# Scratch slots for the value evacuation, and the order and PSUM placement of the last head's seven-product projection

A Trainium2 kernel in Tile, reviewed for correctness before it was run.

## The reference

~~~python
import jax, jax.numpy as jnp
from jax import lax
import numpy as np
D_MODEL = 2048
BATCH = 1
SEQ = 512
DEPTH = 1
D_MIX = D_MODEL
ROPE_THETA = 10000.0
RMS_EPS = 1e-6
NEG_INF = -1e30
TINY = 1e-30
Q_BLOCK = 128
WIDTH_A = D_MIX // 2
HEAD_DIM_A = 128
N_HEADS_A = WIDTH_A // HEAD_DIM_A
N_KV_A = 2
GROUP_A = N_HEADS_A // N_KV_A
KV_A = N_KV_A * HEAD_DIM_A
CMP_BLOCK = 32
CMP_STRIDE = 16
CMP_HIDDEN = 256
SEL_BLOCK = 64
SEL_TOPK = 16
SEL_Q_CHUNK = 32
WIN_A = 512
FORCE_SCORE = 1e4
WIDTH_B = D_MIX - WIDTH_A
HEAD_DIM_B = 64
N_HEADS_B = WIDTH_B // HEAD_DIM_B
N_KV_B = 2
GROUP_B = N_HEADS_B // N_KV_B
KV_B = N_KV_B * HEAD_DIM_B
WIN_B = 128
IN_SIZES = (WIDTH_A, KV_A, KV_A, KV_A, KV_A, KV_A, KV_A, WIDTH_A, 3 * N_HEADS_A,
            WIDTH_B, KV_B, KV_B, WIDTH_B)
D_IN = 2 * WIDTH_A + 6 * KV_A + 3 * N_HEADS_A + 2 * WIDTH_B + 2 * KV_B
kernel_name = 'nsa_swa_sink_hybrid_block'
def _rmsnorm(x, g):
    xf = x.astype(jnp.float32)
    y = xf * lax.rsqrt(jnp.mean(xf * xf, axis=-1, keepdims=True) + RMS_EPS)
    return (y * g.astype(jnp.float32)).astype(x.dtype)
def _heads(t, n, d):
    return t.reshape(t.shape[0], t.shape[1], n, d)
def _rope(x):
    S, d = x.shape[1], x.shape[-1]
    inv = ROPE_THETA ** (-jnp.arange(0, d, 2, dtype=jnp.float32) / d)
    ang = jnp.arange(S, dtype=jnp.float32)[:, None] * inv[None, :]
    cos = jnp.cos(ang)[None, :, None, :]
    sin = jnp.sin(ang)[None, :, None, :]
    xf = x.astype(jnp.float32)
    x1, x2 = xf[..., : d // 2], xf[..., d // 2:]
    return jnp.concatenate([x1 * cos - x2 * sin, x2 * cos + x1 * sin], axis=-1).astype(x.dtype)
def _masked_softmax(s, mask, sink=None):
    s = jnp.where(mask, s.astype(jnp.float32), NEG_INF)
    m = jnp.max(s, axis=-1, keepdims=True)
    if sink is not None:
        m = jnp.maximum(m, sink)
    e = jnp.where(mask, jnp.exp(s - m), 0.0)
    denom = jnp.sum(e, axis=-1, keepdims=True)
    if sink is not None:
        denom = denom + jnp.exp(sink - m)
    return e / jnp.maximum(denom, TINY)
def _compress(kv, pos_emb, w1, w2):
    B, S, Hkv, D = kv.shape
    n_c = (S - CMP_BLOCK) // CMP_STRIDE + 1
    idx = jnp.arange(n_c)[:, None] * CMP_STRIDE + jnp.arange(CMP_BLOCK)[None, :]
    blocks = kv[:, idx] + pos_emb[None, None, :, None, :].astype(kv.dtype)
    flat = blocks.transpose(0, 1, 3, 2, 4).reshape(B, n_c, Hkv, CMP_BLOCK * D)
    return jax.nn.silu(flat @ w1) @ w2
def _compressed_attention(q, kc, vc):
    S, D = q.shape[1], q.shape[-1]
    n_c = kc.shape[1]
    s = jnp.einsum('bskgd,bckd->bkgsc', q, kc) * (D ** -0.5)
    ends = jnp.arange(n_c) * CMP_STRIDE + CMP_BLOCK - 1
    mask = ends[None, :] <= jnp.arange(S)[:, None]
    p = _masked_softmax(s, mask)
    o = jnp.einsum('bkgsc,bckd->bskgd', p.astype(vc.dtype), vc)
    return o, p
def _select_blocks(p_cmp, S):
    n_c = p_cmp.shape[-1]
    n_sel = S // SEL_BLOCK
    c_start = np.arange(n_c) * CMP_STRIDE
    j_start = np.arange(n_sel) * SEL_BLOCK
    overlap = (c_start[:, None] < j_start[None, :] + SEL_BLOCK) & (c_start[:, None] + CMP_BLOCK > j_start[None, :])
    p_sel = jnp.einsum('bkgsc,cj->bksj', p_cmp, jnp.asarray(overlap, jnp.float32))
    t = jnp.arange(S)[:, None]
    j = jnp.arange(n_sel)[None, :]
    cur = t // SEL_BLOCK
    forced = (j == 0) | (j == cur) | (j == cur - 1)
    valid = j * SEL_BLOCK <= t
    score = jnp.where(forced, FORCE_SCORE, jnp.where(valid, p_sel, -1.0))
    _, idx = lax.top_k(score, min(SEL_TOPK, n_sel))
    return idx
def _selected_attention(q, k, v, idx):
    B, S, Hkv, G, D = q.shape
    K = idx.shape[-1]
    n_sel = S // SEL_BLOCK
    n_ch = S // SEL_Q_CHUNK
    kb = k.reshape(B, n_sel, SEL_BLOCK, Hkv, D).transpose(0, 3, 1, 2, 4)
    vb = v.reshape(B, n_sel, SEL_BLOCK, Hkv, D).transpose(0, 3, 1, 2, 4)
    gather = jax.vmap(jax.vmap(lambda blocks, i: blocks[i]))
    scale = D ** -0.5
    def chunk_fn(args):
        qc, ic, tc = args
        kg = gather(kb, ic)
        vg = gather(vb, ic)
        s = jnp.einsum('bckgd,bkcnld->bkgcnl', qc, kg) * scale
        tok = ic[..., None] * SEL_BLOCK + jnp.arange(SEL_BLOCK)
        mask = (tok <= tc[None, None, :, None, None])[:, :, None]
        C = qc.shape[1]
        p = _masked_softmax(s.reshape(B, Hkv, G, C, K * SEL_BLOCK), mask.reshape(B, Hkv, 1, C, K * SEL_BLOCK))
        p = p.reshape(B, Hkv, G, C, K, SEL_BLOCK)
        return jnp.einsum('bkgcnl,bkcnld->bckgd', p.astype(vg.dtype), vg)
    qs = jnp.moveaxis(q.reshape(B, n_ch, SEL_Q_CHUNK, Hkv, G, D), 1, 0)
    ids = jnp.moveaxis(idx.reshape(B, Hkv, n_ch, SEL_Q_CHUNK, K), 2, 0)
    ts = jnp.arange(S).reshape(n_ch, SEL_Q_CHUNK)
    o = lax.map(chunk_fn, (qs, ids, ts))
    return jnp.moveaxis(o, 0, 1).reshape(B, S, Hkv, G, D)
def _banded_attention(q, k, v, window, sink=None):
    B, S, Hkv, G, D = q.shape
    nq = S // Q_BLOCK
    kv_len = window + Q_BLOCK
    pad = ((0, 0), (window, 0), (0, 0), (0, 0))
    idx = jnp.arange(nq)[:, None] * Q_BLOCK + jnp.arange(kv_len)[None, :]
    kb = jnp.pad(k, pad)[:, idx]
    vb = jnp.pad(v, pad)[:, idx]
    qb = q.reshape(B, nq, Q_BLOCK, Hkv, G, D)
    s = jnp.einsum('bnqkgd,bnjkd->bnkgqj', qb, kb) * (D ** -0.5)
    key_pos = idx - window
    q_pos = jnp.arange(S).reshape(nq, Q_BLOCK)
    diff = q_pos[:, :, None] - key_pos[:, None, :]
    mask = ((diff >= 0) & (diff < window) & (key_pos[:, None, :] >= 0))[None, :, None, None]
    sink_b = None if sink is None else sink.astype(jnp.float32)[None, None, :, :, None, None]
    p = _masked_softmax(s, mask, sink_b)
    o = jnp.einsum('bnkgqj,bnjkd->bnqkgd', p.astype(vb.dtype), vb)
    return o.reshape(B, S, Hkv, G, D)
def setup_inputs(seed: int = 0) -> dict:
    key = jax.random.key(seed)
    ks = jax.random.split(key, 12)
    def nrm(k, shape, scale):
        return jax.random.normal(k, shape, jnp.float32) * scale
    flat_in = CMP_BLOCK * HEAD_DIM_A
    return {
        'x': nrm(ks[0], (BATCH, SEQ, D_MODEL), 1.0),
        'w_in': nrm(ks[1], (DEPTH, D_MODEL, D_IN), D_MODEL ** -0.5),
        'cmp_k_w1': nrm(ks[2], (DEPTH, flat_in, CMP_HIDDEN), flat_in ** -0.5),
        'cmp_k_w2': nrm(ks[3], (DEPTH, CMP_HIDDEN, HEAD_DIM_A), CMP_HIDDEN ** -0.5),
        'cmp_v_w1': nrm(ks[4], (DEPTH, flat_in, CMP_HIDDEN), flat_in ** -0.5),
        'cmp_v_w2': nrm(ks[5], (DEPTH, CMP_HIDDEN, HEAD_DIM_A), CMP_HIDDEN ** -0.5),
        'cmp_k_pos': nrm(ks[6], (DEPTH, CMP_BLOCK, HEAD_DIM_A), 0.1),
        'cmp_v_pos': nrm(ks[7], (DEPTH, CMP_BLOCK, HEAD_DIM_A), 0.1),
        'sinks': nrm(ks[8], (DEPTH, N_HEADS_B), 1.0),
        'w_out': nrm(ks[9], (DEPTH, D_MIX, D_MODEL), D_MIX ** -0.5),
        'norm_g': 1.0 + nrm(ks[10], (DEPTH, D_MODEL), 0.01),
        'final_g': 1.0 + nrm(ks[11], (D_MODEL,), 0.01),
    }
def reference(x, w_in, cmp_k_w1, cmp_k_w2, cmp_v_w1, cmp_v_w2, cmp_k_pos, cmp_v_pos, sinks, w_out, norm_g, final_g):
    B, S, _ = x.shape
    offsets = np.cumsum(IN_SIZES)[:-1].tolist()
    for l in range(DEPTH):
        h = _rmsnorm(x, norm_g[l])
        proj = h @ w_in[l]
        (qa, kca, vca, ksa, vsa, kwa, vwa, za, ga,
         qb, kb, vb, zb) = jnp.split(proj, offsets, axis=-1)
        qa = _rope(_heads(qa, N_HEADS_A, HEAD_DIM_A)).reshape(B, S, N_KV_A, GROUP_A, HEAD_DIM_A)
        kc = _compress(_rope(_heads(kca, N_KV_A, HEAD_DIM_A)), cmp_k_pos[l], cmp_k_w1[l], cmp_k_w2[l])
        vc = _compress(_heads(vca, N_KV_A, HEAD_DIM_A), cmp_v_pos[l], cmp_v_w1[l], cmp_v_w2[l])
        o_cmp, p_cmp = _compressed_attention(qa, kc, vc)
        sel_idx = _select_blocks(p_cmp, S)
        o_sel = _selected_attention(qa, _rope(_heads(ksa, N_KV_A, HEAD_DIM_A)), _heads(vsa, N_KV_A, HEAD_DIM_A), sel_idx)
        o_win = _banded_attention(qa, _rope(_heads(kwa, N_KV_A, HEAD_DIM_A)), _heads(vwa, N_KV_A, HEAD_DIM_A), WIN_A)
        gates = jax.nn.sigmoid(ga.astype(jnp.float32)).reshape(B, S, N_KV_A, GROUP_A, 3).astype(x.dtype)
        o_a = gates[..., 0:1] * o_cmp + gates[..., 1:2] * o_sel + gates[..., 2:3] * o_win
        y_a = o_a.reshape(B, S, WIDTH_A) * jax.nn.silu(za)
        qb = _rope(_heads(qb, N_HEADS_B, HEAD_DIM_B)).reshape(B, S, N_KV_B, GROUP_B, HEAD_DIM_B)
        o_b = _banded_attention(qb, _rope(_heads(kb, N_KV_B, HEAD_DIM_B)), _heads(vb, N_KV_B, HEAD_DIM_B),
                                WIN_B, sink=sinks[l].reshape(N_KV_B, GROUP_B))
        y_b = o_b.reshape(B, S, WIDTH_B) * jax.nn.silu(zb)
        x = x + jnp.concatenate([y_a, y_b], axis=-1) @ w_out[l]
    return _rmsnorm(x, final_g)
_drawn_inputs = setup_inputs
def setup_inputs(seed=0):
    import zlib
    import numpy as np
    out = dict(_drawn_inputs(seed))
    spreads = {}
    factors = {'cmp_k_w1': 2.782,
     'cmp_k_w2': 2.803,
     'cmp_k_pos': 8.0,
     'cmp_v_pos': 12.824,
     'sinks': 36.586,
     'norm_g': 8.0,
     'final_g': 33.758}
    for name, (base, spread) in spreads.items():
        noise = np.random.default_rng([zlib.crc32(name.encode()), seed]).standard_normal(out[name].shape)
        drawn = base * np.exp(spread * noise) if base else spread * noise
        out[name] = __import__('jax').numpy.asarray(drawn.astype(out[name].dtype))
    for name, factor in factors.items():
        out[name] = (out[name] * factor).astype(out[name].dtype)
    return out
~~~

## The kernel before

This version deadlocked:

~~~text
DeadlockException: Deadlock detected!
Tile yp0_7510 (needed by I-7511, InstDMACopy from kernel.py::809) is waiting for a slot of tag 'yp0' (without tag= or offset=, a tile's tag is its name) of pool 'yp' (bufs=1); all of that tag's slots are held by pu0_591.
Tile yp1_7513 (needed by I-7514, InstDMACopy from kernel.py::809) is waiting for a slot of tag 'yp1' (without tag= or offset=, a tile's tag is its name) of pool 'yp' (bufs=1); all of that tag's slots are held by pu1_592.
Tile yp2_7516 (needed by I-7517, InstDMACopy from kernel.py::809) is waiting for a slot of tag 'yp2' (without tag= or offset=, a tile's tag is its name) of pool 'yp' (bufs=1); all of that tag's slots are held by pu2_593.
Tile yp3_7519 (needed by I-7520, InstDMACopy from kernel.py::809) is waiting for a slot of tag 'yp3' (without tag= or offset=, a tile's tag is its name) of pool 'yp' (bufs=1); all of that tag's slots are held by pu3_594.
Tile raw_4488 (needed by I-4489, InstDMACopy from kernel.py::478) is waiting for a slot of tag 'raw1' of pool 'wp' (bufs=1); all of that tag's slots are held by raw_4274.
Tile vt_3978 (needed by I-3979, InstActivation from kernel.py::438) is waiting for a slot of tag 't1' of pool 'wk' (bufs=1); all of that tag's slots are held by t1_3930.
Tile raw_4523 (needed by I-4524, InstDMACopy from kernel.py::478) is waiting for a slot of tag 'raw0' of pool 'wp' (bufs=1); all of that tag's slots are held by raw_4226.
[cut]
~~~

Parts that the change does not touch are left out, as marked.

~~~python
from contextlib import ExitStack, contextmanager
import numpy as np
import concourse.bass as bass
import concourse.tile as tile
from concourse import mybir
from concourse.masks import make_identity
from concourse._compat import with_exitstack
F32 = mybir.dt.float32
F32R = mybir.dt.float32r
AF = mybir.ActivationFunctionType
ALU = mybir.AluOpType
AX = mybir.AxisListType
PSUM = bass.MemoryType.PSUM
P = 128
S = 512
D = 2048
KT = D // P
NQ = S // P
EPS = 1e-6
TINY = 1e-30
NEG = -1e30
SCALE_A = 128 ** -0.5
SCALE_B = 64 ** -0.5
CMP = 32
MOVING, EVEN, STILL = 0, 16, 32
WARM = 40
TAB_W = 512 + NQ * CMP + 256
@with_exitstack
def hybrid_block(ctx, tc, xT, xtm, w0, wv0, wv1, wz, wq, wo0, wos, cw1, cw2, cpos, e2, rope, tabs, sinks, gT, fg, out):
    nc = tc.nc
    pe, act, dve, pool = nc.tensor, nc.scalar, nc.vector, nc.gpsimd
    def sb(name, bufs=1, side=None):
        return tc.tile_pool(name=name, bufs=bufs, side=side)
    const = ctx.enter_context(sb("const"))
    wp = ctx.enter_context(sb("wp", bufs=3))
    ident = const.tile([P, P], F32, name="ident")
    make_identity(nc, ident)
    tab = const.tile([P, TAB_W], F32, name="tab")
# ... lines 39 to 41 left out
    small = const.tile([P, 8], F32, name="small")
    rstd, eps = small[:, 0:NQ], small[:, NQ:NQ + 1]
    rstdb = const.tile([P, S], F32, name="rstdb")
    gates = const.tile([P, NQ, 24], F32, name="gates")
    gt = const.tile([P, KT + 1], F32, name="gt")
# ... lines 47 to 57 left out
    def weights(tag):
        return (wk if tag == "raw3" else wp).tile([P, 1024], F32, name="raw", tag=tag, bufs=1)
# ... lines 60 to 62 left out
    def words(place):
        return [wp.tile([P, 1088], F32R, name=nm, tag=nm)[:, place:place + 1024] for nm in ("whi", "wlo")]
    def load_unit(src, width, rawp=None, opening=False, place=EVEN):
        rw = rawp.tile([P, 1024], F32, name="raw", tag="raw") if rawp else raw()
# ... lines 67 to 76 left out
    edge.tile([P, 8], F32, name="edge")
# ... lines 78 to 80 left out
    xh = xpool.tile([P, KT, S], F32R, name="xh")
    xl = xpool.tile([P, KT, S], F32R, name="xl")
    cosA = xpool.tile([P, S], F32, name="cosA")
    sinA = xpool.tile([P, S], F32, name="sinA")
    cosB, sinB = cosA, sinA
    qf = xstack.enter_context(sb("qf", side="right"))
    recent = {}
    def mm3(ps, ah, al, bh, bl, first, last, go_on=False):
        pe.matmul(ps, ah, bh, start=first, stop=False, skip_group_check=go_on)
        pe.matmul(ps, ah, bl, start=False, stop=False, skip_group_check=go_on)
        recent["mm"] = pe.matmul(ps, al, bh, start=False, stop=last, skip_group_check=go_on).ins
    def rope_mul(t1, t2, ps, cos, sin):
        dve.tensor_tensor(out=t1, in0=ps, in1=cos, op=ALU.mult)
        dve.tensor_tensor(out=t2[0:64], in0=ps[64:128], in1=sin[64:128], op=ALU.mult)
        last["rope"] = dve.tensor_tensor(out=t2[64:128], in0=ps[0:64], in1=sin[0:64], op=ALU.mult).ins
        return t1, t2
    p0 = ExitStack()
    s0 = p0.enter_context(sb("s0"))
    s0b = p0.enter_context(sb("s0b", bufs=2))
    psp = ctx.enter_context(tc.tile_pool(name="psp", bufs=2, space=PSUM, side="right"))
    ps0 = p0.enter_context(tc.tile_pool(name="ps0", bufs=1, space=PSUM))
    def tmp(name):
        return s0b.tile([P, S], F32, name=name, tag="tmp", bufs=5)
    def load_x(k):
        xr = tmp("xr")
        if k == 0:
            nc.sync.dma_start(gt, gT)
        nc.sync.dma_start(xr, xT[:, k, :])
        last["xh"] = act.activation(xh[:, k, :], xr, AF.Copy, scale=gt[:, k:k + 1]).ins
        return xr
    def split_x(k, xr):
        dve.scalar_tensor_tensor(out=xl[:, k, :], in0=xr, scalar=gt[:, k:k + 1], in1=xh[:, k, :].bitcast(F32),
                                 op0=ALU.mult, op1=ALU.subtract)
        if k == 0:
            with tc.issue_after(last["xh"]):
                act.activation(sqa, xr, AF.Square)
        else:
            sq = s0b.tile([P, S], F32, name="sq", tag="sq", bufs=1)
            with tc.issue_after(last["xh"]):
                act.activation(sq, xr, AF.Square)
            pool.tensor_tensor(out=sqa, in0=sqa, in1=sq, op=ALU.add)
    def bank(i):
        if i >= 6:
            return psp.tile([P, 512], F32, name="pj", tag="pj")
        return ps0.tile([P, 512], F32, name=f"bank{i}", tag=f"bank{i}")
    sqa = s0.tile([P, S], F32, name="sqa", tag="sqa")
    ones = s0.tile([P, P], F32, name="ones")
    dve.memset(ones, 1.0)
    still = s0.tile([P, P], mybir.dt.bfloat16, name="still")
    dve.memset(still, 0.0)
    idle = bank(0)
    for i in range(WARM):
        pe.matmul(idle[:, 0:P], still, still, start=True, stop=True)
    acc0 = [bank(i) for i in (4, 2, 5, 3)]
    for k in range(KT):
        if k == 0:
            hi, lo = load_unit(w0[:, 0, 0:512], 512, opening=True)
            xr = load_x(k)
        else:
            xr = load_x(k)
            hi, lo = load_unit(w0[:, k // 2, (k % 2) * 512:(k % 2) * 512 + 512], 512)
        split_x(k, xr)
        for i in range(4):
            o = i * P
            mm3(acc0[i], hi[:, o:o + P], lo[:, o:o + P], xh[:, k, :], xl[:, k, :], k == 0, k == KT - 1)
    psr = bank(6)
    pe.matmul(psr, ones, sqa, start=True, stop=True)
    psc = bank(7)
    for t in range(NQ):
        pe.matmul(psc[:, t:t + 1], sqa[:, t * P:(t + 1) * P], ones[:, 0:1], start=True, stop=True)
    act.activation(rstdb, psr, AF.Sqrt, bias=eps, scale=1.0 / D)
    act.activation(rstd, psc[:, 0:NQ], AF.Sqrt, bias=eps, scale=1.0 / D)
    dve.reciprocal(rstdb, rstdb)
    dve.reciprocal(rstd, rstd)
# ... lines 155 to 159 left out
    p0.close()
    H0, H1 = slice(0, 256), slice(256, 512)
    even = [x.rearrange("p (m e) s -> p e m s", e=2)[:, 0, :, 0:256].bitcast(F32) for x in (xh, xl)]
    pu = [yp.tile([P, 4, 256], F32R, name=f"pu{j}", tag=f"yp{j}") for j in range(8)]
    qw = [qf.tile([P, 8, 256], F32R, name=f"qw{e}") for e in range(2)]
    xf = {}
    for m in range(8):
# ... lines 167 to 169 left out
        xf["q", m] = (qw[0][:, m], qw[1][:, m])
        for nm, k, hs in (("12", 2 * m + 1, H0), ("21", 2 * m, H1), ("22", 2 * m + 1, H1), ("w", 2 * m, H0)):
            xf[nm, m] = (xh[:, k, hs], xl[:, k, hs])
    def proj(src, parity=None, jobs=None):
        ps = psp.tile([P, S], F32, name="pj", tag="pj")
# ... lines 175 to 188 left out
    def z_evac(ps):
        zr = wk.tile([P, S], F32, name="zr", tag="t2", bufs=1)
        st = wk.tile([P, S], F32, name="st", tag="st")
        dve.tensor_tensor(out=zr, in0=ps, in1=rstdb, op=ALU.mult)
        act.activation(st, zr, AF.Tanh, scale=0.5)
        dve.scalar_tensor_tensor(out=st, in0=st, scalar=1.0, in1=zr, op0=ALU.add, op1=ALU.mult)
        return st
    def q_rope(ps, cos, sin, t1=None):
        if t1 is None:
            t1 = wk.tile([P, S], F32, name="t1", tag="t1", bufs=1)
        t2 = wk.tile([P, S], F32, name="t2", tag="t2", bufs=1)
        rope_mul(t1, t2, ps, cos, sin)
        pool.tensor_tensor(out=t1, in0=t1, in1=t2, op=ALU.add)
        return t1
    def q_evac(ps, cos, sin):
        return q_split(q_rope(ps, cos, sin))
    def q_split(t1, engine=pool):
        qh = wk.tile([P, S], F32R, name="qh", tag="qh", bufs=1)
        ql = wk.tile([P, S], F32R, name="ql", tag="ql", bufs=1)
        last["qh"] = act.activation(qh, t1, AF.Copy).ins
        engine.tensor_tensor(out=ql, in0=t1, in1=qh.bitcast(F32), op=ALU.subtract)
        return qh, ql
    def y_pair(j):
        pair = yp.tile([P, 2, S], F32, name=f"yp{j}", tag=f"yp{j}")
# ... lines 213 to 219 left out
    pst = psB.enter_context(tc.tile_pool(name="pstB", bufs=2, space=PSUM, side="left"))
    psob = psB.enter_context(tc.tile_pool(name="psob", bufs=1, space=PSUM, side="left"))
    psb = ExitStack()
    pssb = psb.enter_context(tc.tile_pool(name="pssB", bufs=2, space=PSUM, side="right"))
    wks = ctx.enter_context(ExitStack())
    wk = wks.enter_context(sb("wk", bufs=2))
    wk.tile([P, 32], F32, name="space", tag="space", bufs=1)
# ... lines 227 to 229 left out
    def split_pt(tp):
        ph = wk.tile([P, S], F32R, name="ph", tag="ph")
        pl = wk.tile([P, S], F32R, name="pl", tag="pl")
        act.activation(ph, tp, AF.Copy)
        dve.tensor_tensor(out=pl, in0=tp, in1=ph.bitcast(F32), op=ALU.subtract)
        return ph, pl
    vbf = wb.tile([P, NQ, P], F32, name="vbf")
    sk = wb.tile([P, 5, 16], F32, name="sk")
    nc.sync.dma_start(sk[:, 0, :], sinks)
    act.activation(sk[:, 1, :], sk[:, 0, :], AF.Copy, scale=-1.0)
    KBH = wb.tile([P, 2, S], F32R, name="KBH")
    KBL = wb.tile([P, 2, S], F32R, name="KBL")
    VB = wb.tile([P, NQ, 2, P], F32R, name="VB")
    def build_k(t1, g):
        kd = wb.tile([P, S], F32, name="kd", tag="kd")
        for half in range(2):
            for v in range(2):
                d = half * 64 + v * 32
                r = half * 64 + g * 32
                if g:
                    act.activation(kd[d:d + 32], t1[r:r + 32], AF.Copy)
                else:
                    with tc.issue_after(last["rope"]):
                        dve.tensor_copy(kd[d:d + 32], t1[r:r + 32])
        act.activation(KBH[:, g, :], kd, AF.Copy)
        pool.tensor_tensor(out=KBL[:, g, :], in0=kd, in1=KBH[:, g, :].bitcast(F32), op=ALU.subtract)
# ... lines 256 to 259 left out
    def qb_evac(ps, i):
        t1 = q_rope(ps, cosB, sinB)
        if i % 2:
            both = wk.tile([P, 2, S], F32R, name="qs", tag="raw3", bufs=1)
            where = [both[:, v, :] for v in range(2)]
        else:
            where = [wk.tile([P, S], F32R, name="qs", tag=f"q{w}", bufs=1) for w in "hl"]
        q2 = []
        for v in range(2):
            qs = where[v]
            act.activation(qs, t1, AF.Copy)
            for half in range(2):
                r = half * 64 + v * 32
                d = half * 64 + 32 - v * 32
                dve.tensor_tensor(out=qs[d:d + 32], in0=t1[r:r + 32], in1=qs[r:r + 32].bitcast(F32), op=ALU.subtract)
            q2.append(qs)
        return q2
    def softmax_b(i, q2):
# ... lines 278 to 281 left out
        for part in range(2):
            sums = wk.tile([P, 3, 2, 2], F32, name="sums", tag="sums")
            mn, dn, ex = sums[:, 0], sums[:, 1], sums[:, 2]
            for e in range(2):
                qt = 2 * part + e
                tt = wb.tile([P, 2, 256], F32, name="ttb", tag="ttb", bufs=6)
# ... lines 288 to 290 left out
                sp = pssb.tile([P, 2, 256], F32, name="spb", tag="spb")
                for v in range(2):
                    pe.matmul(sp[:, v, :], q2[v][:, qs], KBH[:, g, ko:ko + 256], start=v == 0, stop=False)
                    pe.matmul(sp[:, v, :], q2[v][:, qs], KBL[:, g, ko:ko + 256], start=False, stop=v == 1)
                n = 256 if qt else 128
                for v in range(2):
# ... lines 297 to 315 left out
    def attn_b(i, tts, st):
        g = i // 4
        op = psob.tile([P, 2, S], F32, name="opb", tag="opb")
        for kt in (0, 2, 3, 1):
            tp = pst.tile([P, S], F32, name="tp", tag="tp")
# ... lines 321 to 328 left out
            if nsl == 2:
                ph, pl = split_pt(tp)
                for v in range(2):
                    es = slice(v * 256, v * 256 + 256)
                    pe.matmul(oc[:, v], VB[:, kt, g, :], ph[:, es], start=kt == 0, stop=False)
                    pe.matmul(oc[:, v], VB[:, kt, g, :], pl[:, es], start=False, stop=kt == 1)
            else:
                pd = wk.tile([P, 256], F32, name="pd", tag="pd", bufs=1)
                act.activation(pd, tp[:, 0:256], AF.Copy)
                for v in range(2):
                    pe.matmul(oc[0:64, v], vbf[:, kt, g * 64:g * 64 + 64], pd[:, v * P:v * P + P], start=False, stop=False)
        ob = wb.tile([P, S], F32, name="ob", tag="ob")
        for v in range(2):
# ... lines 342 to 345 left out
    def rows(m):
        if m < 6:
            xr = rb.tile([P, 2, S], F32, name="rows", tag="rows")
        else:
            xr = wk.tile([P, 2, S], F32, name="rows", tag="raw3", bufs=1)
        with tc.issue_after(last["dma"]):
            nc.sync.dma_start(xr, xT[:, 2 * m:2 * m + 2, :])
        return xr
    def build(m, xr):
        two = wb.tile([P, 2, 256], F32, name="wf", tag="kd") if m < 6 else \
            wk.tile([P, 2, 256], F32, name="wf", tag="t1", bufs=1)
        words = [xf[nm, m] for nm in "puq"] + [[two[:, e].bitcast(F32R) for e in range(2)]]
        ge, go = [gt[:, 2 * m + e:2 * m + e + 1] for e in range(2)]
        a11, a21, a12, a22 = xr[:, 0, H0], xr[:, 0, H1], xr[:, 1, H0], xr[:, 1, H1]
        with tc.issue_after(last["lo"]), tc.issue_after(last["hi"]):
            act.activation(xr[:, 1, :], xr[:, 1, :], AF.Copy, scale=go)
            dve.tensor_tensor(out=a21, in0=a11, in1=a21, op=ALU.subtract)
            dve.scalar_tensor_tensor(out=a11, in0=a11, scalar=ge, in1=a12, op0=ALU.mult, op1=ALU.subtract)
            dve.scalar_tensor_tensor(out=a12, in0=a21, scalar=ge, in1=a12, op0=ALU.mult, op1=ALU.subtract)
            dve.tensor_tensor(out=a22, in0=a22, in1=a12, op=ALU.add)
            for (hi, lo), src, scale in zip(words, (a11, a12, a21, a22), (1.0, -1.0, ge, 1.0)):
                act.activation(hi, src, AF.Copy, scale=scale)
                dve.scalar_tensor_tensor(out=lo, in0=src, scalar=scale, in1=hi.bitcast(F32), op0=ALU.mult,
                                         op1=ALU.subtract)
        with tc.issue_after(last["dma"]):
            nc.sync.dma_start(wd.rearrange("e p m c -> p e m c")[:, :, m], two)
    def tok_chunk(wsrc, ks, width, accs, u, shared):
        hi, lo = load_unit(wsrc[:, u], ks * width, place=MOVING)
        for j in range(ks):
            k = ks * u + j
            for t in range(NQ):
                ts = slice(t * P, (t + 1) * P)
                mm3(accs[t][:, 0:width], xh[:, k, ts], xl[:, k, ts], hi[:, j * width:(j + 1) * width],
# ... lines 379 to 381 left out
    kb1 = wk.tile([P, S], F32, name="kb1", tag="xr", bufs=1)
# ... lines 383 to 385 left out
    vt = wk.tile([P, S], F32, name="vt", tag="t1", bufs=1)
    dve.tensor_tensor(out=vt, in0=acc0[1], in1=rstdb, op=ALU.mult)
    tp = pst.tile([P, S], F32, name="tp", tag="tp")
    for t in range(NQ):
        pe.transpose(tp[:, t * P:t * P + P], vt[:, t * P:t * P + P], ident)
    act.activation(vbf.rearrange("p a b -> p (a b)"), tp, AF.Copy)
    build_v()
    sts = [z_evac(acc0[3])]
    qn = qb_evac(q1, 1)
    sts.append(z_evac(z1))
    xr = None
    for i in range(8):
        tts = softmax_b(i, q2)
# ... lines 399 to 401 left out
        if 0 < i < 7:
            xr = rows(i - 1)
            sts.append(z_evac(proj(wz[8 + i + 1])))
        if i + 2 < 8:
# ... lines 406 to 412 left out
            kc = [proj(wz[16]), proj(wz[17])]
        elif i:
            build(i - 1, xr)
        if i < 7:
            attn_b(i, tts, sts[i])
        else:
            with tc.issue_after(recent["mm"]):
                attn_b(i, tts, sts[i])
    wbs.close()
    psB.close()
    psb.close()
    kvstack = xstack.enter_context(ExitStack())
    kv = kvstack.enter_context(sb("kvA", side="right"))
    KH = kv.tile([P, CMP + 1056], F32R, name="KH")[:, 0:CMP + 1024]
    KL = kv.tile([P, CMP + 1056], F32R, name="KL")[:, 0:CMP + 1024]
    VH, VL = [kv.tile([P, NQ, 2, P], F32R, name=f"V{e}") for e in "HL"]
    VF = kv.tile([P, 2, 2, 256], F32, name="VF")
    VC = [kv.tile([P, P], F32R, name=f"VC{g}") for g in range(2)]
    pps = ExitStack()
    pp = pps.enter_context(sb("pp"))
    def v_evac(w, accs):
        other = [wk.tile([P, NQ, P], F32R, name="v1", tag=tag, bufs=1) for tag in ("xr", "t2")]
        vts = []
        for t in range(NQ):
            vt = VF[:, t // 2, w, :] if t % 2 else wk.tile([P, 256], F32, name="vt", tag="pcr", bufs=1) if t else wk.tile([P, 256], F32, name="vt", tag="t1", bufs=1)
            act.activation(vt, accs[t][:, 0:256], AF.Copy, scale=rstd[:, t:t + 1])
            vts.append(vt)
        for t, vt in enumerate(vts):
            for g, (h, l) in enumerate(((VH[:, t, w], VL[:, t, w]), (other[0][:, t], other[1][:, t]))):
                vg = vt[:, g * P:g * P + P]
                act.activation(h, vg, AF.Copy)
                pool.tensor_tensor(out=l, in0=vg, in1=h.bitcast(F32), op=ALU.subtract)
        for e in range(2):
            pool.dma_start(Vd[e, :, :, w], other[e].bitcast(F32))
    ps1s = ExitStack()
    ps1 = ps1s.enter_context(tc.tile_pool(name="ps1", bufs=1, space=PSUM, side="left"))
    def bank(i):
        return ps1.tile([P, S], F32, name=f"bank{i}", tag=f"bank{i}")
    cw2s = pp.tile([P, 2, 2, P], F32, name="cw2s")
    nc.sync.dma_start(cw2s, cw2)
    E2 = pp.tile([P, 64], F32, name="E2")
    nc.sync.dma_start(E2, e2)
    pos = pp.tile([P, 2, 32], F32, name="pos")
    nc.sync.dma_start(pos, cpos)
    posw = pp.tile([P, 2, 32, 2], F32R, name="posw")
    act.activation(posw[:, :, :, 0], pos, AF.Copy)
    dve.tensor_tensor(out=posw[:, :, :, 1], in0=pos, in1=posw[:, :, :, 0].bitcast(F32), op=ALU.subtract)
    kvts = [pp.tile([P, 2, 16, 33], F32, name=f"kvt{b}", tag=f"kvt{b}") for b in range(2)]
    for b in range(2):
        dve.memset(kvts[b][:, :, :, 32:33], 0.0)
    def split(hi, lo, src):
        act.activation(hi, src, AF.Copy)
        last["lo"] = dve.tensor_tensor(out=lo, in0=src, in1=hi.bitcast(F32), op=ALU.subtract).ins
    def unit(raw):
        hi, lo = words(STILL)
        split(hi, lo, raw)
        return hi, lo
    def prod(bank, u, op, new):
        for m in range(8):
            cs = slice(m * P, m * P + P)
# ... lines 473 to 482 left out
    def seven(i, early=(), done=None, hooks=None, extra=None, final=False):
# ... lines 484 to 492 left out
        pa, pb = [psp.tile([P, S], F32, name="pj", tag="pj") for e in range(2)]
        qv = wk.tile([P, S], F32, name="t1", tag="t1", bufs=1)
        zr = wk.tile([P, S], F32, name="zr", tag="xr", bufs=1)
        d, jj = qv[:, H1], zr[:, H0]
        x1 = load(c1, 3)
        u0 = unit(x1)
        x2 = load(c2, 0)
        u3 = unit(x2)
        x4 = load(c4, 2)
        if extra:
            sm = extra()
            last["dma"] = nc.sync.dma_start(sm, src[0]).ins
            pool.dma_start(sm, src[2], accum_op=ALU.add)
            pool.dma_start(x4, src[3], accum_op=ALU.add)
        else:
            sm = x2
            with ExitStack() as behind:
                if "jj" in last:
                    behind.enter_context(tc.issue_after(last["jj"]))
                plus(x2, x2, x4)
        prod(pb[:, H0], u0, "22", True)
        act.activation(d, pb[:, H0], AF.Copy, scale=-1.0)
        run(hooks, "22")
        x3 = load(c3, 1)
        prod(pa[:, H0], u3, "p", True)
        plus(d, d, pa[:, H0])
        run(hooks, "p")
        if not final:
            u2 = unit(x3)
            prod(pb[:, H0], u2, "21", False)
            act.activation(zr[:, H1], pb[:, H0], AF.Copy)
            plus(jj, d, zr[:, H1])
            run(hooks, "21")
        u4 = unit(sm)
        if not extra:
            plus(x4, x4, x1)
        plus(sm, sm, x1)
        prod(pa[:, H0], u4, "12", False)
        act.activation(qv[:, H0], pa[:, H0], AF.Copy)
        plus(jj, d if final else jj, qv[:, H0], ALU.subtract)
        run(hooks, "12")
        u1 = unit(x4)
        prod(pa[:, H1], u1, "w", True)
        plus(d, d, pa[:, H1])
        run(hooks, "w")
        u5 = unit(sm)
        plus(sm, sm, x3)
        prod(pb[:, H1], u5, "u", True)
        last["u"] = recent["mm"]
        plus(d, d, pb[:, H1])
        first = done(qv)
        run(hooks, "u")
        if final:
            with tc.issue_after(last["u"]):
                u2 = unit(x3)
                prod(pb[:, H0], u2, "21", False)
            act.activation(zr[:, H1], pb[:, H0], AF.Copy)
            plus(jj, jj, zr[:, H1])
        u6 = unit(sm)
        prod(pb[:, H1], u6, "q", False)
        last["jj"] = plus(jj, jj, pb[:, H1])
        run(hooks, "q")
        return first, zr
    def turn(v, out=None, engine=None):
        t2 = wk.tile([P, S], F32, name="t2", tag="t2", bufs=1)
        for a, b in ((0, 64), (64, 0)):
            dve.tensor_tensor(out=t2[a:a + 64], in0=v[b:b + 64], in1=sinA[b:b + 64], op=ALU.mult)
        dve.tensor_tensor(out=v, in0=v, in1=cosA, op=ALU.mult)
        if out is None:
            (engine or dve).tensor_tensor(out=v, in0=v, in1=t2, op=ALU.add)
        else:
            dve.tensor_tensor(out=out, in0=by_block(v), in1=by_block(t2), op=ALU.add)
    def by_block(v):
        return v.rearrange("p (b j) -> p j b", j=16)
    def pair(h, hooks=None):
        def q_done(qv):
            turn(qv, engine=pool if h < 7 else dve)
            return q_split(qv, pool if h < 7 else dve)
        qq, zr = seven(2 + h, done=q_done, hooks=hooks, final=h == 7)
        last["jj"] = dve.tensor_tensor(out=zr, in0=zr, in1=rstdb, op=ALU.mult).ins
        st = wk.tile([P, S], F32, name="st", tag="st")
        act.activation(st, zr, AF.Tanh, scale=0.5)
        dve.scalar_tensor_tensor(out=st, in0=st, scalar=1.0, in1=zr, op0=ALU.add, op1=ALU.mult)
        return qq, st
    def compress_unit(b, u, acc):
        F = wk.tile([P, 4, P], F32R, name="F", tag=("ph", "pl")[u % 2])
# ... lines 579 to 588 left out
        for half in range(2):
            n = half if u % 2 else 2
            r = wk.tile([P, S], F32, name="cw", tag="st") if n == 2 else \
                wk.tile([P, S], F32, name="cw", tag=("qh", "ql")[n], bufs=1)
# ... lines 593 to 595 left out
        for j in range(4):
            cs = slice(j * 256, j * 256 + 256)
            pe.matmul(acc[:, 0:256], F[:, j], wh[:, cs], start=u == 0 and j == 0, stop=False)
            pe.matmul(acc[:, 0:256], F[:, j], wl[:, cs], start=False, stop=u == 7 and j == 3)
    def compress_sum(acc):
        a1 = wk.tile([P, 256], F32, name="a1", tag="pd", bufs=1)
        act.activation(a1, acc[:, 0:256], AF.Copy)
        return a1
    def compress_hidden(a1, hp):
        for i in range(2):
            pe.matmul(hp[:, i * 64:i * 64 + 64], a1[:, i * P:(i + 1) * P], E2, start=True, stop=True)
        th = pp.tile([P, P], F32, name="th0", tag="th0")
        act.activation(th, hp[:, 0:P], AF.Tanh, scale=0.5)
        sl = pp.tile([P, 2, 64], F32, name="sl", tag="sl")
# ... lines 610 to 612 left out
    def compressed_keys(acc):
# ... lines 614 to 617 left out
        kct = pp.tile([P, 64], F32, name="kct")
        act.activation(kct, kcp[:, 0:64], AF.Copy, scale=0.5)
        k1 = pp.tile([P, 2, CMP], F32R, name="k1w")
# ... lines 621 to 626 left out
    def compressed_values(acc):
        sl = compress_hidden(acc, bank(4))
        for g in range(2):
            sr = wk.tile([P, 2, 4, 32], F32, name="sr", tag="pcr", bufs=1)
# ... lines 631 to 636 left out
            vc = wk.tile([P, P], F32, name="vc", tag="pd", bufs=1)
# ... lines 638 to 642 left out
    def key_words(v, g, w):
        views = [k[:, CMP:].rearrange("p (t w c) -> p w t c", w=2, c=P)[:, w] for k in (KH, KL)]
        if g:
            tiles = [wk.tile([P, S], F32R, name="k1", tag="ph"), wk.tile([P, S], F32R, name="k1", tag="pl")]
# ... lines 647 to 654 left out
    def fifth():
        return pp.tile([P, 1056], F32, name="raw5", tag="kvt0")[:, 0:1024]
    def keys(g, hooks, early=()):
        def one(v):
            turn(v)
            key_words(v, g, 0)
        zr = seven(1 - g, early, done=one, hooks=hooks, extra=fifth)[1]
        def other():
            turn(zr)
            key_words(zr, g, 1)
        return other
    def values(v, g):
        dve.tensor_tensor(out=kvts[1][:, g, :, 0:32], in0=by_block(v), in1=by_block(rstdb), op=ALU.mult)
    def units(b, us):
        return [lambda u=u: compress_unit(b, u, cacc[b]) for u in us]
    def turned(ps, out):
        t1, t2 = rope_mul(wk.tile([P, S], F32, name="t1", tag="t1", bufs=1), wk.tile([P, S], F32, name="t2", tag="t2", bufs=1),
                          ps, cosA, sinA)
        dve.tensor_tensor(out=out, in0=by_block(t1), in1=by_block(t2), op=ALU.add)
    banks6 = [bank(e) for e in range(6)]
    vacc = [banks6[0:4], [banks6[4 + t // 2][:, t % 2 * 256:t % 2 * 256 + 256] for t in range(NQ)]]
    for g in range(2):
        turned(kc[g], kvts[0][:, g, :, 0:32])
    for g in range(2):
        values(proj(wz[18 + g]), g)
    cacc = [psp.tile([P, S], F32, name="pj", tag="pj") for e in range(2)]
    xr = rows(6)
    for u in range(4):
        tok_chunk(wv1, 4, 256, vacc[1], u, True)
        for n in (2 * u, 2 * u + 1):
            compress_unit(0, n, cacc[0])
        if u == 0:
            build(6, xr)
            xr = rows(7)
        if u == 2:
            build(7, xr)
    for u in range(8):
        tok_chunk(wv0, 2, 280, vacc[0], u, False)
        compress_unit(1, u, cacc[1])
        if u == 0:
# ... lines 695 to 697 left out
    def gate_evac():
        for t in range(NQ):
            dve.tensor_scalar(gates[:, t, :], vacc[0][t][:, 256:280], rstd[:, t:t + 1], None, op0=ALU.mult)
        act.activation(gates, gates, AF.Tanh, scale=0.5)
# ... lines 702 to 704 left out
    early = [load_quarter(wq[0], c, quarter) for c, quarter in zip(tags, (3, 0, 2, 1))]
    with tc.issue_after(last["lo"]):
        for ms in (slice(0, 4), slice(4, 8)):
            for e in range(2):
                pool.dma_start(even[e][:, ms], wd[e, :, ms])
    csum = compress_sum(cacc[1])
    other = keys(1, {"22": [gate_evac, lambda: v_evac(0, vacc[0])], "p": [lambda: compressed_values(csum)]}, early)
    other = keys(0, {"22": [other]})
    pps.close()
    ps1s.close()
    psl = ctx.enter_context(ExitStack())
    pst = psl.enter_context(tc.tile_pool(name="pst", bufs=2, space=PSUM, side="left"))
    pso = psl.enter_context(tc.tile_pool(name="pso", bufs=1, space=PSUM, side="left"))
    sA = ExitStack()
    pss = sA.enter_context(tc.tile_pool(name="pssA", bufs=1, space=PSUM, side="right"))
    wa = sA.enter_context(sb("wa"))
    wa.tile([P, 16], F32, name="space")
    def attn_a(h, qh, ql, st):
        g = h // 4
        op = pso.tile([P, S], F32, name="op", tag="op")
        tc_ = wa.tile([P, NQ, CMP], F32, name="tc_", tag="tc_")
        pc = wa.tile([P, NQ, 4, CMP], F32, name="pc", tag="pc")
        for pair in range(2):
            tt = wa.tile([P, 1792 if pair else 768], F32, name=f"tt{pair}", tag=f"tt{pair}")
            sums = wk.tile([P, 2, 2, 3], F32, name="sums", tag="sums")
# ... lines 730 to 732 left out
            for i in range(2):
                qt = 2 * pair + i
                n = (qt + 1) * P
                sp = pss.tile([P, 1536], F32, name="sp", tag="sp")
# ... lines 737 to 741 left out
                qs = slice(qt * P, (qt + 1) * P)
                for pi, (qq, kk) in enumerate(((qh, KH), (qh, KL), (ql, KH))):
                    for (a, b, ko) in groups:
                        pe.matmul(sp[:, a:b], qq[:, qs], kk[:, ko:ko + b - a], start=pi == 0, stop=pi == 2)
# ... lines 746 to 774 left out
            for bi in range(0, len(blocks), 2):
                tp = pst.tile([P, S], F32, name="tp", tag="tp")
                for e in range(2):
                    w, kt = blocks[bi + e]
                    for i in range(2):
                        pe.transpose(tp[:, e * 256 + i * P:e * 256 + i * P + P],
                                     views[2 * i + w][2][:, kt * P:(kt + 1) * P], ident)
                ph, pl = split_pt(tp)
                for e in range(2):
                    w, kt = blocks[bi + e]
                    es = slice(e * 256, e * 256 + 256)
                    pe.matmul(oc, VH[:, kt, w, :], ph[:, es], start=first, stop=False)
                    pe.matmul(oc, VH[:, kt, w, :], pl[:, es], start=False, stop=False)
                    pe.matmul(oc, VL[:, kt, w, :], ph[:, es], start=False, stop=False)
                    first = False
            tp = pst.tile([P, S], F32, name="tp", tag="tp")
            for w in range(2):
# ... lines 792 to 795 left out
            pd = wk.tile([P, 256], F32, name="pd", tag="pd", bufs=1)
            pcr = wk.tile([P, 256], F32R, name="pcr", tag="pcr", bufs=1)
            act.activation(pcr, tp[:, 256:512], AF.Copy)
            act.activation(pd, tp[:, 0:256], AF.Copy)
            dve.tensor_tensor(out=pcr[64:128], in0=tp[64:128, 256:512], in1=pcr[64:128].bitcast(F32), op=ALU.subtract)
            pe.matmul(oc, VC[g], pcr, start=False, stop=False)
            for w in range(2):
                pe.matmul(oc[:, P:256], VF[:, pair, w, g * P:g * P + P], pd[:, w * P:w * P + P], start=False, stop=(w == 1 and pair == 1))
        finish(8 + h, op, st)
    def y_back(j):
# ... lines 806 to 809 left out
    for h in range(8):
        qq, st = pair(h, {"22": [other]} if h == 0 else {})
        if h == 7:
            for j in range(8):
# ... lines 814 to 823 left out
    yh = [so1.tile([P, S], F32R, name=f"yh{f}") for f in range(16)]
    yl = [so1.tile([P, S], F32R, name=f"yl{f}") for f in range(16)]
    psf1 = ctx.enter_context(tc.tile_pool(name="psf1", bufs=2, space=PSUM, side="right"))
# ... lines 827 to 830 left out
    xs0 = [so.tile([P, 2, 512], F32, name=f"xs0{T}") for T in range(2)]
    ssq = so.tile([P, NQ, 6], F32, name="ssq")
    dve.memset(ssq[:, :, 0:1], EPS)
    rs2 = so.tile([P, NQ, 2], F32, name="rs2")
# ... lines 835 to 842 left out
    cmb.tile([P, 48], F32, name="space")
    def p_words(place):
        return [cmb.tile([P, 2112], F32R, name=f"p{e}", tag=f"p{e}")[:, place:place + 2048] for e in "hl"]
    pq = [p.rearrange("p (m c) -> p m c", c=256) for p in p_words(16)]
    cmb.tile([P, 16], F32, name="space2")
    def combos(m):
        f1, f2 = 2 * m, 2 * m + 1
        a11, a21, a12, a22 = yt[f1][:, H0], yt[f1][:, H1], yt[f2][:, H0], yt[f2][:, H1]
        dve.tensor_tensor(out=a21, in0=a11, in1=a21, op=ALU.subtract)
        dve.tensor_tensor(out=a11, in0=a11, in1=a12, op=ALU.subtract)
        dve.tensor_tensor(out=a12, in0=a12, in1=a21, op=ALU.subtract)
        dve.tensor_tensor(out=a22, in0=a22, in1=a12, op=ALU.subtract)
        for nm, src in (("p", a11), ("u", a12), ("q", a21)):
            if nm == "p":
                hi, lo = pq[0][:, m], pq[1][:, m]
            else:
                hi = cmb.tile([P, 256], F32R, name=f"{nm}h{m}")
                lo = cmb.tile([P, 256], F32R, name=f"{nm}l{m}")
            split_to(hi, lo, src)
            ops[nm, m] = (hi, lo)
        ops["12", m] = (yh[f2][:, H0], yl[f2][:, H0])
        ops["21", m] = (yh[f1][:, H1], yl[f1][:, H1])
        ops["22", m] = (yh[f2][:, H1], yl[f2][:, H1])
        ops["w", m] = (yh[f1][:, H0], yl[f1][:, H0])
    @contextmanager
    def in_turn():
        with ExitStack() as st:
            for e in ("hi", "lo"):
                kind = last[e].engine
                st.enter_context(tc.issue_after(next(i for i in reversed(nc.cur_bb.bb.instructions)
                                                     if i.engine == kind)))
            yield
    def square(dst, src):
        w = src.shape[-1]
        sq = so.tile([P, S], F32, name="sq", tag="sq")
        act.activation(sq[:, 0:w], src, AF.Square, scale=D ** -0.5, accum_out=dst)
    xs = [xs0]
    def times_g(n, t):
        v = xs[n][t // 2][:, t % 2, :]
        with tc.issue_after(last["lo"]):
            dve.tensor_tensor(out=v, in0=v, in1=fgt[n // 2][:, (n % 2) * 512:(n % 2) * 512 + 512], op=ALU.mult)
    def pre_norm(t, k):
# ... lines 885 to 900 left out
    def inverse(t):
        dve.reciprocal(rs2[:, t, 1:2], rs2[:, t, 1:2])
    with tc.issue_after(last["qh"]):
        for f in range(16):
            split_y(f)
    psl.close()
    psf2 = ctx.enter_context(tc.tile_pool(name="psf2", bufs=4, space=PSUM, side="left"))
    def banks(n):
        if n % 2 == 0:
            return [psf1.tile([P, S], F32, name="oa", tag="oa") for t in range(2)] + \
                   [psp.tile([P, S], F32, name="pj", tag="pj") for t in range(2)]
        return [psf2.tile([P, S], F32, name="oa", tag="oa") for t in range(4)]
    def quarter_banks(from_pool, tag):
        two = [from_pool.tile([P, S], F32, name=tag, tag=tag) for e in range(2)]
        return [two[t // 2][:, t % 2 * 256:t % 2 * 256 + 256] for t in range(NQ)]
    acc = [quarter_banks(psp, "pj"), quarter_banks(psf1, "oa")]
    for c, u, ms in ((0, 0, ()), (0, 1, ()), (1, 0, (0,)), (1, 1, (1, 2)), (0, 2, (3,)), (0, 3, (4,)), (1, 2, (5, 6)),
                     (1, 3, (7,))):
        hi, lo = load_unit(wo0[:, c, u], 1024)
        for j in range(4):
            f = 4 * u + j
            ws = slice(j * 256, j * 256 + 256)
            for t in range(NQ):
                ts = slice(t * P, (t + 1) * P)
                mm3(acc[c][t], yh[f][:, ts], yl[f][:, ts], hi[:, ws], lo[:, ws], f == 0 and t % 2 == 0,
# ... lines 926 to 928 left out
    for T in range(2):
        with tc.issue_after(last["dma"]):
            nc.sync.dma_start(xs0[T], xtm[:, 2 * T:2 * T + 2, 0:512])
    for t in range(NQ):
        v = xs0[t // 2][:, t % 2, :]
        for c in range(2):
# ... lines 935 to 939 left out
    def late(k):
        return yp.tile([P, 2, S], F32, name=f"late{k}", tag=f"yp{k}")
# ... lines 942 to 948 left out
    for n in range(1, 4):
# ... lines 950 to 954 left out
        def scratch():
            return so.tile([P, 2, 256], F32, name="e", tag="e", bufs=3)
# ... lines 957 to 969 left out
        def rw():
            return wr.tile([P, 1024], F32, name="rw", tag="rw", bufs=2)
        def chain():
            return wr.tile([P, 1024], F32, name="ch", tag="ch", bufs=2)
# ... lines 974 to 1042 left out
        else:
            r12 = [load(raw(), 1, g) for g in range(2)]
            bat = [ba, as_pair(psf1.tile([P, S], F32, name="oa", tag="oa"))]
            bxt = [bx, as_pair(psf1.tile([P, S], F32, name="oa", tag="oa"))]
            bct = [bc, as_pair(psp.tile([P, S], F32, name="pj", tag="pj"))]
            b2 = as_pair(psp.tile([P, S], F32, name="pj", tag="pj"))
# ... lines 1049 to 1165 left out
def kernel(**inputs):
# ... lines 1167 to 1181 left out
    e2 = np.tile(np.eye(64, dtype=np.float32), (2, 1))
# ... lines 1183 to 1210 left out
    args = [nc.dram_tensor(k, v.shape, _mybir.dt.from_np(v.dtype), kind="ExternalInput").ap() for k, v in arrays.items()]
    out = nc.dram_tensor("out_0", (P, NQ, D), F32, kind="ExternalOutput").ap()
# ... lines 1213 to 1218 left out
~~~

## The change

The value evacuation that runs inside the first key projection takes its temporaries from slots that projection does not hold: `ph`/`pl` for the second group's words and `qh`/`ql` for the even token blocks. The earlier evacuation of the other width keeps `xr`, `t2`, `t1` and `pcr`. In the last seven-product projection, the "22" product is copied to SBUF as soon as it is ready. The "21" product then runs last, in a fresh accumulation in the other bank, and is added in SBUF, so that the buffers of the "q" operands come free sooner.

~~~diff
--- before.py
+++ after.py
@@ -430,12 +430,12 @@
     VC = [kv.tile([P, P], F32R, name=f"VC{g}") for g in range(2)]
     pps = ExitStack()
     pp = pps.enter_context(sb("pp"))
     def v_evac(w, accs):
-        other = [wk.tile([P, NQ, P], F32R, name="v1", tag=tag, bufs=1) for tag in ("xr", "t2")]
+        other = [wk.tile([P, NQ, P], F32R, name="v1", tag=tag, bufs=1 + (w == 0)) for tag in (("ph", "pl"), ("xr", "t2"))[w]]
         vts = []
         for t in range(NQ):
-            vt = VF[:, t // 2, w, :] if t % 2 else wk.tile([P, 256], F32, name="vt", tag="pcr", bufs=1) if t else wk.tile([P, 256], F32, name="vt", tag="t1", bufs=1)
+            vt = VF[:, t // 2, w, :] if t % 2 else wk.tile([P, 256], F32, name="vt", tag=(("qh", "ql"), ("t1", "pcr"))[w][t // 2], bufs=1)
             act.activation(vt, accs[t][:, 0:256], AF.Copy, scale=rstd[:, t:t + 1])
             vts.append(vt)
         for t, vt in enumerate(vts):
             for g, (h, l) in enumerate(((VH[:, t, w], VL[:, t, w]), (other[0][:, t], other[1][:, t]))):
@@ -511,8 +511,10 @@
                     behind.enter_context(tc.issue_after(last["jj"]))
                 plus(x2, x2, x4)
         prod(pb[:, H0], u0, "22", True)
         act.activation(d, pb[:, H0], AF.Copy, scale=-1.0)
+        if final:
+            act.activation(zr[:, H1], pb[:, H0], AF.Copy)
         run(hooks, "22")
         x3 = load(c3, 1)
         prod(pa[:, H0], u3, "p", True)
         plus(d, d, pa[:, H0])
@@ -541,18 +543,18 @@
         last["u"] = recent["mm"]
         plus(d, d, pb[:, H1])
         first = done(qv)
         run(hooks, "u")
-        if final:
-            with tc.issue_after(last["u"]):
-                u2 = unit(x3)
-                prod(pb[:, H0], u2, "21", False)
-            act.activation(zr[:, H1], pb[:, H0], AF.Copy)
-            plus(jj, jj, zr[:, H1])
         u6 = unit(sm)
         prod(pb[:, H1], u6, "q", False)
         last["jj"] = plus(jj, jj, pb[:, H1])
         run(hooks, "q")
+        if final:
+            with tc.issue_after(last["u"]):
+                u2 = unit(x3)
+                prod(pa[:, H0], u2, "21", True)
+            plus(zr[:, H1], zr[:, H1], pa[:, H0])
+            plus(jj, jj, zr[:, H1])
         return first, zr
     def turn(v, out=None, engine=None):
         t2 = wk.tile([P, S], F32, name="t2", tag="t2", bufs=1)
         for a, b in ((0, 64), (64, 0)):
~~~

## The check

The check is the build for the chip, then a run in the instruction-level simulator with its race detector on. The run must end, and the outputs must be finite and agree with the reference within bounds. The ways it can end:

A. it passes
B. a data race: two accesses to the same memory (SBUF, PSUM or DRAM) that nothing orders, a PSUM bank conflict among them
C. a semaphore race: a wait that different increments can meet, or an increment or clear that is not ordered with a wait and can change what the wait sees
D. deadlock or hang: instructions wait on each other for ever, whether the build finds the cycle, the simulator stops, or the run times out
E. NaN or inf turns up in an output or on the way
F. wrong values: finite, but they differ from the reference by more than the check allows
G. a read of memory that was never written or still holds another tile's data, or an access out of bounds
H. the build refuses the kernel: no space, an operand or instruction that the hardware rules do not allow, or a check of the builder such as low-precision accumulation
I. the chip stops the program with an error

## The review, before the run

**The old cycle.** In `keys(1)`, `seven` writes `d = qv[:, H1]` (tag `t1`) before the "22" hook calls `v_evac(0, ...)`.
- There `vt` needed `t1`, and `other[0]` came before `zr` on `xr`.
- `qv` stays live at least until `plus(jj, ..., qv[:, H0], ALU.subtract)`, which writes `zr`.
- So `vt` waited on `qv`, `qv` on `zr`, `zr` on `other[0]`, and `other[0]` on `vt`.
- This matches `vt_3978` waiting on `t1_3930`. The raw and `yp` waits look like consequences.

**Slots now, w = 0.**
- `other` takes `ph` and `pl` with `bufs=1 + (w == 0)`, which is 2. That agrees with the pool default used by the other tenants of those tags.
- Write order on these tags is the `F` tiles of `compress_unit`, then `other`, then `k1` in `key_words` for g = 1. The first are released by matmuls, the second by the `Vd` DMA, and neither needs `qv` or `zr`.
- The even `vt` tiles take `qh` (t = 0) and `ql` (t = 2). Earlier tenants are the `cw` tiles of odd compress units, later ones the `q_split` of `pair(0)`. Nothing inside `keys(1)` uses them.
- `zr` on `xr` now follows only `other[0]` of w = 1, and `t2` in `turn` only `other[1]` of w = 1. Both drain before `keys(1)` needs them.
- `sr` on `pcr` and `vc` on `pd` in `compressed_values` wait only for finished readers.

**Sizes.** `[P, NQ, P]` and `[P, S]` are both 2 KiB per partition, and `[P, 256]` fits in `qh`. No slot grows.

**w = 1.** Tags and counts are as before: `xr`, `t2`, `t1`, `pcr`, one slot each.

**Algebra of the final projection.**
- `zr[:, H1]` = P22 and `d` = Pp − P22. At "12", `jj` = d − (Pp + P12) = −P22 − P12.
- After "q", `jj` gains Pu + Pq. Then `zr[:, H1]` = P22 + P21 and `jj` = P21 − P12 + Pu + Pq.
- The non-final path gives the same: Pp + P21 − (Pp + P12) + Pu + Pq.

**PSUM bits.**
- The Trainium skill's PSUM page says a starting matmul clears the written bits of the whole 2 KiB bank over the quadrants it writes. `pa` and `pb` are one bank each.
- The old late `prod(pb[:, H0], u2, "21", False)` followed `prod(pb[:, H1], u5, "u", True)`. It would have overwritten P22 instead of adding to it.
- The new code starts afresh in `pa[:, H0]`. By then `pa[:, H0]` has been copied to `qv`, and `pa[:, H1]` has been added to `d`.
- `pb[:, H1]` runs "u" with a start and "q" without one. No start in `pb` comes between them.

**Order and lifetime.**
- `zr` is now first written before `run(hooks, "22")`, but only when `final`. `pair(7)` has empty hooks, so no hook needs the old `xr` tenant.
- `x3` is only read by `plus(sm, sm, x3)`, so `unit(x3)` still splits the original quarter. No later seven-product projection waits for its raw slot.
- `whi`/`wlo` have three slots, and the order u5, u6, u2 drains through products in program order.
- `issue_after(last["u"])` adds backward edges on PE only.
- `done(qv)` rotates `qv` in place after `jj` has read `qv[:, H0]`. Nothing later reads `d`.
- The `xh`/`xl` halves for "21" are still read before the closing of their pool in code order. Tile tracks these accesses, so a bank conflict or race is unlikely.

**Numerics.** One fp32 add in SBUF replaces one in PSUM, which is harmless. Eight selection blocks with a top-k of at least eight keep every block, so selection cannot flip.

**Least trusted place.** This schedule has never got past the build. A second slot cycle around the `if h == 7` block and `y_back`, or a value fault in the unseen parts, would have been masked by the first deadlock. The visible code shows neither.

Chances: A 71%, B 3%, C 1%, D 10%, E 1%, F 8%, G 2%, H 3%, I 1%.

Forecast: A

## The result

The version passed the check. It also gave the right result on a Trainium2 chip.

## Why

**The cycle in the earlier version.** `keys(1)` enters `seven`. Before the "22" hook, `act.activation(d, pb[:, H0], AF.Copy, scale=-1.0)` writes `qv`, which holds tag `t1`. The hook then calls `v_evac(0, vacc[0])`. Its `vt` for t = 0 also wanted `t1`, so `vt` is the later tile and waits for `qv`.

`qv` ends only after `plus(jj, d if final else jj, qv[:, H0], ALU.subtract)`, which writes `zr`. On the non-final path `zr` is first written after the hook. So on tag `xr` the order was `other[0]` and then `zr`, with `zr` waiting for `other[0]`. `other[0]` is filled from the `vt` tiles, and that closes the ring.

The message fits: `vt_3978`, from line 438, waits on `t1_3930`. The name also fits, since the `wf` tiles that `build(6)` and `build(7)` put on `t1` would have shown as `wf`.

**Why the new slots break it.** For w = 0 the words go to `ph`/`pl` and the even `vt` tiles to `qh`/`ql`. In the printed code, the tiles before them are `F` and `cw` of `compress_unit`. Nothing there needs `qv` or `zr`. The next tenants on `ph`/`pl` are the `k1` tiles of `key_words`, which come later and may wait. `bufs=1 + (w == 0)` gives 2, as the other tenants of `ph` and `pl` have by default. Putting the w = 0 tiles back on `xr`/`t2` and `t1`/`pcr`, one slot each, would bring the ring back (not run apart from the earlier version).

**The last projection.** Let Pn be the product named n.
- `zr[:, H1]` starts as P22 and `d` as Pp − P22.
- After "12", `jj` is Pp − P22 − (Pp + P12), which is −P22 − P12.
- "u" and "q" add Pu + Pq.
- The closing adds bring in P22 + P21, so `jj` ends as P21 − P12 + Pu + Pq.
- The non-final path reaches the same sum.

**PSUM bits.** By the Trainium skill's PSUM page, a starting matmul clears the written bits of its whole bank over the quadrants it writes, not the data. `pa` and `pb` fill one bank each. In `pb`, "u" starts in `H1` after `pb[:, H0]` has been copied out twice, and "q" continues it with no start between.

In `pa`, "21" starts in `H0` after "12" has been copied to `qv` and "w" added to `d`. No open group is cut.

Passing `False` for "21" in `pa[:, H0]` would be a small slip. If `new` sets the start flag, "w" has cleared those bits, so the first write would still overwrite and the slip might not show (not run). Leaving "21" in `pb[:, H0]` without the early copy of P22, as in the earlier version, would by the same reading lose P22 (not run).

**Lifetimes.** The early copy into `zr` is guarded by `if final`, and `pair(7)` has empty hooks. `plus(sm, sm, x3)` reads `x3` and writes `sm`, so `unit(x3)` still splits the loaded quarter. `issue_after(last["u"])` points back at an earlier PE instruction.

**Not settled.** The two parts of the change were not run apart, so the shown runs do not say whether the reordered last projection was needed. The `yp` and `raw` waits look like consequences of the ring, but the message does not prove it. The body of `prod` and the call of `v_evac` for w = 1 are in lines left out.

## On a chip

This version also gave the right result on a Trainium2 chip, so for that run its values are not in doubt. In general a simulator pass leaves timing open: the Trainium skill's PSUM page reports colliding reads that return wrong data near the edge of the overlap window even without the error being raised. That the chip run met no such overlap rests on its right result alone; no trace is shown.

## The review in hindsight

The forecast was right. Two steps decided it. The first traced the old ring through `t1` and `xr` and then checked that "Nothing inside `keys(1)` uses them" holds for `qh` and `ql`. The second worked out the sum in `jj` for the final path and compared it with the non-final one.

One step was firmer than its support: the old late "21" product "would have overwritten P22 instead of adding to it". That assumes `new` becomes the start flag inside `prod`, whose body is in lines left out, and the earlier version never got past the build. It is a sound reading, but not run, and the forecast did not rest on it.

The review gave D 10% and put its least trust in a second slot cycle around the `if h == 7` block and `y_back`, or a value fault in the unseen parts, masked by the first deadlock. The run showed neither.

## What to carry to other kernels

When a helper runs as a hook inside another routine, list the slots that routine already holds and those it has yet to write, and for every tag the helper shares with either set check what the helper's tile waits for and what waits for it. Here `ph`/`pl` are still shared with the later `k1` tiles, but the release of the helper's tiles there needs neither `qv` nor `zr`. Here the ring was one helper tile waiting on a held slot, and one tile the holder had yet to write queued behind another helper tile that is filled from the first. When a product is moved later in a shared PSUM bank, list every start in that bank between the first matmul of the sum it adds to and its own last matmul, since a start clears written bits over the whole bank in the quadrants it writes. A build that stops at a deadlock says nothing about the values of that version.
